# A change to a kernel

A Trainium2 kernel in raw Bass. Each change is traced through the code before it is run; then its result is given, and at the end why.

## The inputs

From the reference program:

~~~python
D_MODEL = 1024
BATCH = 1
SEQ = 256
DEPTH = 1
ROPE_THETA = 500000.0
EPS = 1e-6
Q_BLOCK = 128
A_HEADS = 8
A_KV_HEADS = 2
A_HEAD_DIM = 64
A_ROT_DIM = A_HEAD_DIM // 4
IDX_HEADS = 8
IDX_DIM = 64
IDX_ROT_DIM = IDX_DIM // 4
INDEX_TOPK_MAX = 256
B_HEADS = 8
B_Q_RANK = 256
B_KV_RANK = 128
B_NOPE_DIM = 64
B_ROPE_DIM = 32
B_V_DIM = 64
D_FF = 2816
CONV_WIDTH = 3
A_Q_W = A_HEADS * A_HEAD_DIM
A_KV_W = A_KV_HEADS * A_HEAD_DIM
IDX_Q_W = IDX_HEADS * IDX_DIM
B_OUT_W = B_HEADS * B_V_DIM
IN_SPLITS = [A_Q_W, A_KV_W, A_KV_W, IDX_Q_W, IDX_DIM, IDX_HEADS,
             B_Q_RANK, B_KV_RANK, B_ROPE_DIM, D_MODEL, D_MODEL]
IN_PROJ_W = int(sum(IN_SPLITS))
IN_OFFSETS = [int(o) for o in np.cumsum(IN_SPLITS)[:-1]]
DEPTH_2 = 2
N_MIXERS = 2
N_A_LAYERS = (DEPTH_2 + 1) // 2
N_B_LAYERS = DEPTH_2 // 2
HGRN_EXPAND = 128
HGRN_HEADS = D_MODEL // HGRN_EXPAND
HGRN_FDIM = HGRN_HEADS * HGRN_EXPAND
HGRN_IDIM = D_MODEL // HGRN_HEADS
HGRN_CHUNK = 64
ATTN_HEADS = 8
def setup_inputs(seed=0):
    out = dict(first_inputs(seed))
    for name, value in second_inputs(seed + 1).items():
        if name != "x":
            out[name + "_2"] = value
    return out
def setup_inputs(seed=0):
    import zlib
    import numpy as np
    out = dict(_drawn_inputs(seed))
    spreads = {}
    factors = {'idx_k_norm_g': 3.418,
     'q_a_norm_g': 8.0,
     'kv_a_norm_g': 8.0,
     'norm_ffn_g': 3.147,
     'conv_b': 5.811,
     'norm_mix_2': 3.91,
     'norm_ffn_2': 3.038,
     'hgrn_lb_logits_2': 6.549,
     'hgrn_out_norm_2': 4.887,
     'final_norm_2': 2.829}
    for name, (base, spread) in spreads.items():
        noise = np.random.default_rng([zlib.crc32(name.encode()), seed]).standard_normal(out[name].shape)
        drawn = base * np.exp(spread * noise) if base else spread * noise
        out[name] = __import__('jax').numpy.asarray(drawn.astype(out[name].dtype))
    for name, factor in factors.items():
        out[name] = (out[name] * factor).astype(out[name].dtype)
    return out
~~~

## The kernel

This version passes the check below. Parts that the changes do not touch are left out, as marked.

~~~python
import math
from contextlib import ExitStack
import concourse.bass as bass
import numpy as np
from concourse import mybir
F32 = mybir.dt.float32
F32R = mybir.dt.float32r
I32 = mybir.dt.int32
ALU = mybir.AluOpType
ACT = mybir.ActivationFunctionType
AX_X = mybir.AxisListType.X
P = 128
S = 256
TT = S // P
D = 1024
# ... lines 16 to 30 left out
IN_BLOCKS = ((C_IK, C_G), (C_IQ, C_IK), (C_AQ, C_AK), (C_AK, C_IQ))
GROUP_BANKS = (0, 1, 2, 3, 6, 1, 0, 1, 4, 5, 3, 0, 1)
HALVES = {1: 0, 2: 2, 4: 6, 5: 8, 6: 10, 7: 12, 8: 14}
# ... lines 34 to 39 left out
K_ID, K_BUCKET, K_FREQ, K_END = 0, 128, 128 + BIAS_LEN, 128 + BIAS_LEN + 24
# ... lines 41 to 43 left out
NEAR = 32
# ... lines 45 to 88 left out
    for c0, c1 in IN_BLOCKS:
# ... lines 90 to 135 left out
def build(nc, a, out):
    granules, G = plan_granules()
    RING = 3
    GW = 2048
    QK = (2, 3, 4, 5, 6, 7, 8, 9)
    ahead2 = {16: (8,), 17: (9,), 18: (10,), 19: (11,), 20: (12,), 21: (13, 14), 22: (15,)}
    with ExitStack() as ctx:
        def sb(name, shape, dt=F32):
            return ctx.enter_context(nc.sbuf_tensor(name, shape, dt))
        raw = sb("raw", [P, RING, GW])
        w_hi = sb("w_hi", [P, RING, GW], F32R)
        w_lo = sb("w_lo", [P, RING, GW], F32R)
        x_both = sb("x_both", [P, DC, 2, S], F32R)
        x_hi, x_lo = x_both[:, :, 0, :], x_both[:, :, 1, :]
# ... lines 150 to 152 left out
        xn = sb("xn", [P, TT, D])
        g_final = sb("g_final", [P, D])
        const = sb("const", [P, K_END])
        vcol = sb("vcol", [P, 3, 88])
        stat = sb("stat", [P, 196])
# ... lines 158 to 161 left out
        ps = ctx.enter_context(nc.psum_tensor("ps", [P, 8, 512], F32))
        bias_scratch = nc.dram_tensor("bias_scratch", (COPIES, HEADS, BIAS_LEN), F32, kind="Internal").ap()
        ident = const[:, K_ID:K_ID + P]
# ... lines 165 to 199 left out
        scaled = region(6144, TT, D)
# ... lines 201 to 203 left out
        K = region(2048, HEADS, S)
# ... lines 205 to 215 left out
        v_m = region(4096, TT, D)
# ... lines 217 to 219 left out
        ssq = stat[:, 0:18]
        var = stat[:, 18:36]
        rstd = stat[:, 36:54]
        half_rstd = ssq[:, 0:2]
        ssq6, var6, rstd6 = stat[:, 54:60], stat[:, 60:66], stat[:, 66:72]
        w_idx = stat[:, 72:88]
        top8 = stat[:, 88:104]
        neg_max = stat[:, 108:112]
        row_sum = stat[:, 112:116]
        row_inv = stat[:, 116:120]
        lb = stat[:, 120:128]
        lb_rest = stat[:, 128:136]
# ... lines 232 to 243 stand in the diff
            row_ready half_turned half_hi half_lo grow_in last_gate og_part og_scaled f_half f_sum q_half q_sum
            proj_copied gate_copied ssq6_ready var6_ready rstd6_ready c_scaled idx_ready qk_ready kr_ready
            group_done group_copied uq_part dots_done relu_done relu_used qb_copied qb_ready kv_copied v_copied
            scores_done neg_ready exp_done prob_ready probT_done probT_copied pv_done o_copied
            ohi_ready olo_ready
            up_half up_taken conv_first conv_step conv_done mo_lo ob_lo part_done column_done b_gated a_gated ident_ready masks_ready gated hid_ready hhi_ready hlo_ready
            f_sig f_ready q_ready x_ready pairs_zero pairs_done pairs_used pairs_copied
# ... lines 251 to 253 left out
        raw_in = [ctx.enter_context(nc.semaphore(f"raw_in{i}")) for i in range(RING)]
        x_in = [ctx.enter_context(nc.semaphore(f"x_in{i}")) for i in range(TT)]
        block = ctx.enter_context(nc.Block())
        def granule_views(n):
            name, layer, k0, kc, c0, cols = granules[n]
            dst = raw[:, n % RING, 0:kc * cols].rearrange("p (c n) -> p c n", c=kc)
            return dst, cols
# ... lines 261 to 273 left out
        def half_row(half):
            return slice(512 * half, 512 * half + 512)
# ... lines 276 to 285 left out
        def _(sp):
            def load(n, i=None, step=None):
                name, layer, k0, kc, c0, cols = granules[n]
# ... lines 289 to 292 left out
                if i is None:
                    src = w[k0 * P:(k0 + kc) * P, c0:c0 + cols]
                elif step == "columns":
                    src = w[k0 * P:(k0 + kc) * P, bass.ds(sp.snap(i * 512 + c0), cols)]
                else:
                    src = w[bass.ds(sp.snap(i * 512 + k0 * P), kc * P), c0:c0 + cols]
                dst, _ = granule_views(n)
                src = src.rearrange("(c p) n -> p c n", p=P)
                if n >= RING:
                    sp.wait_ge(s["lo_ready"], more + (n - RING + 1))
                sp.dma_start(dst, src).then_inc(raw_in[n % RING], 16)
            def load_ffn(n0):
                for n in range(n0, n0 + 5):
                    load(n)
                with sp.Fori(0, 3) as i:
                    for j in range(6):
                        load(n0 + 5 + j, i, "columns" if j % 3 < 2 else "rows")
                for n in range(n0 + 23, n0 + 33):
                    load(n)
            for t in range(TT):
                sp.dma_start(h[:, t, :], a["x"][0, P * t:P * t + P, :]).then_inc(x_in[t], 16)
# ... lines 314 to 320 stand in the diff
            taps = a["conv_w"][0].rearrange("j (c p) -> j c p", p=P)
            for j in range(3):
                sp.dma_start(vrow[44 * (j % 2):44 * (j % 2) + 44, 1 + j // 2, :], taps[j]).then_inc(s["taps_in"], 16)
            sp.dma_start(vrow[44:88, 2, :], a["conv_b"][0].rearrange("(c p) -> c p", p=P)).then_inc(s["taps_in"], 16)
            for n in range(RING, G["ffn0"]):
                load(n)
            load_ffn(G["ffn0"])
            for n in range(G["hf"], G["ffn1"]):
                load(n)
            load_ffn(G["ffn1"])
            for n in range(G["mq"], G["ffn2"]):
                load(n)
            load_ffn(G["ffn2"])
            sp.wait_ge(s["out_b"], 1)
            sp.dma_start(out[0, 0:P, 512:D], h[:, 0, 512:D]).then_inc(s["out_done"], 16)
# ... lines 336 to 342 stand in the diff
            then = Chain(pool, s["pool_step"])
            def power(src, dst, ready, n, signal):
                w = src.shape[1]
                pool.wait_ge(ready, n)
                pool.tensor_tensor(dst, src, minus_half[:, 0:w], ALU.pow).then_inc(signal, 1)
            pool.dma_start(pos_i[:, :], a["positions"][0].rearrange("(t p) -> p t", p=P), allow_slow_non_contiguous=True).then_inc(s["pos_in"], 16)
            pool.dma_start(table[0:NBUCKET, :], a["rel_bias_table_2"]).then_inc(s["table_in"], 16)
            pool.wait_ge(s["setup"], 2)
            def inverse_rms(m):
                for t in range(TT):
                    c = 2 * m + t
                    power(var[:, c:c + 1], rstd[:, c:c + 1], s["var_ready"], c + 1, s["rstd_ready"])
            inverse_rms(0)
            pool.wait_ge(s["hi_ready"], 1)
            pool.dma_start(const[:, K_BUCKET:K_END], a["const"][:, K_BUCKET:K_END]).then_inc(s["shapes_in"], 16)
            pool.dma_start(posrow_i, a["positions"][0].partition_broadcast(P)).then_inc(s["posrow_in"], 16)
            pool.dma_start(g_ik, a["idx_k_norm_g"][0].partition_broadcast(P)).then_inc(s["gain_in"], 16)
# ... lines 360 to 385 left out
            pool.dma_start(g_final[:, :], a["norm_final_g"].partition_broadcast(P)).then_inc(s["final_in"], 16)
# ... lines 387 to 393 left out
            for t in range(TT):
                power(var[:, 6 + t:7 + t], rstd[:, 6 + t:7 + t], s["var_ready"], 6 + 2 * t, s["rstd_ready"])
                if t == 0:
                    n = G["hf"]
                    pool.wait_ge(s["row_ready"], step(3, 0, 1))
                    pool.wait_ge(s["hi_ready"], n + 1)
                    pool.wait_ge(s["lo_ready"], n)
                    pool.tensor_tensor(w_lo[:, n % RING, :], raw[:, n % RING, :], f32(w_hi[:, n % RING, :]), ALU.subtract).then_inc(s["lo_ready"], 1)
            for t in range(TT):
                power(var[:, 4 + t:5 + t], rstd[:, 4 + t:5 + t], s["var_ready"], 8, s["rstd_ready"])
            for t in range(TT):
                pool.wait_ge(s["rstd_ready"], 7 + t)
                pool.wait_ge(s["scaled_done"], 2 * t + 2)
                pool.wait_ge(s["ssq_ready"], 6 + 2 * t)
# ... lines 408 to 429 left out
        def _(act):
            then = Chain(act, s["act_step"])
            def hi(n, i=None):
                more, turns = (0, 0) if i is None else (6 * i, 32 * i)
                _, _, _, kc, _, cols = granules[n]
                act.wait_ge(raw_in[n % RING], turns + 16 * (n // RING + 1))
                if n >= RING:
                    act.wait_ge(s["products_done"], more + (n - RING + 1))
                act.activation(w_hi[:, n % RING, 0:kc * cols], raw[:, n % RING, 0:kc * cols], ACT.Copy).then_inc(s["hi_ready"], 1)
            def hi_of(*ns):
                for n in ns:
                    hi(n)
            def first_operand_hi(c0, c1):
                for c in range(c0, c1):
                    if c % 2 == 0:
                        act.wait_ge(s["xt_done"], c // 2 + 1)
                    act.activation(x_hi[:, c, :], ps[:, c // 2, 256 * (c % 2):256 * (c % 2) + 256], ACT.Copy,
                                   scale=vcol[:, 0, V_MIX1 + c:V_MIX1 + c + 1]).then_inc(s["xhi_ready"], 1)
            def operand_hi(k, t, half, scale=1.0):
                act.wait_ge(s["half_turned"], step(k, t, half))
                act.activation(x_hi[:, 4 * half:4 * half + 4, P * t:P * t + P],
                               ps[:, turned(k, t, half), :].rearrange("p (a b) -> p a b", a=4), ACT.Copy, scale=scale).then_inc(s["half_hi"], 1)
            def square(m, t, c):
# ... lines 453 to 456 left out
                act.activation(xn[:, t, half_row(c)], h[:, t, half_row(c)], ACT.Square, accum_out=acc).then_inc(
                    s["ssq_ready" if c else "half_ready"], 1)
            def units(first, count, psum_scores, copy_o, extra):
                def exps(u):
                    act.wait_ge(s["neg_ready"], u + 1)
                    for j in range(2):
                        src, dst = psum_scores(u, j)
                        ins = act.activation(dst, src, ACT.Exp, scale=1.0,
                                             bias=neg_max[:, 2 * (u % 2) + j:2 * (u % 2) + j + 1],
                                             accum_out=row_sum[:, 2 * (u % 2) + j:2 * (u % 2) + j + 1])
# ... lines 467 to 473 left out
                for u in range(first, first + count):
                    if u + 1 < first + count:
# ... lines 476 to 479 left out
                    n, dst = prob_T_of(u)
                    act.activation(dst, ps[:, u % 2, 0:n], ACT.Copy).then_inc(s["probT_copied"], 1)
                    extra(u)
                output(first + count - 1)
# ... lines 484 to 489 left out
            act.activation(stat[:, 158:159], minus_half[:, 0:1], ACT.Square).then_inc(s["warmed"], 1)
            act.dma_start(const[:, K_ID:K_ID + P], a["const"][:, K_ID:K_ID + P]).then_inc(s["const_in"], 16)
            act.dma_start(vrow[V_MIX1:V_MIX1 + 8, 0, :], a["norm_mix_g"].rearrange("l (c p) -> (l c) p", p=P)).then_inc(s["mix_in"], 16)
            for r, name in ((V_LB, "hgrn_lb_logits_2"), (V_CQ, "q_a_norm_g"), (V_CKV, "kv_a_norm_g")):
                v = a[name]
                v = v.rearrange("l (c p) -> (l c) p", p=P)
                act.dma_start(vrow[r:r + v.shape[0], 0, :], v).then_inc(s["small_in"], 16)
# ... lines 497 to 510 stand in the diff
            def copy_proj(b):
                c0, c1 = IN_BLOCKS[b]
                act.wait_ge(s["products_done"], 2 * b + 2)
                bank = 4 + 2 * (b % 2)
                act.wait_ge(s["rstd_ready"], 2)
                for t in range(TT):
                    ins = act.activation(proj[:, t, c0:c1], ps[:, bank + t, 0:c1 - c0], ACT.Copy, scale=rstd[:, t:t + 1])
                ins.then_inc(s["proj_copied"], 1)
            def copy_gate(b, last, bank):
                act.wait_ge(s["products_done"], last + 1)
                act.wait_ge(s["gate_scale"], 1)
                for t in range(TT):
                    ins = act.activation(gates[:, t, 512 * b:512 * b + 512], ps[:, bank + t, :], ACT.Tanh, scale=half_rstd[:, t:t + 1])
                ins.then_inc(s["gate_copied"], 1)
            def group(n, dst, src, scale=1.0):
                act.wait_ge(s["group_done"], n + 1)
                act.activation(dst, src, ACT.Copy, scale=scale).then_inc(s["group_copied"], 1)
# ... lines 528 to 535 left out
            act.activation(ident_r[:, :], ident, ACT.Copy).then_inc(s["ident_ready"], 1)
# ... lines 537 to 552 left out
            act.activation(vcol[:, 0, 8:V_END], ps[:, 3, 184:176 + V_END], ACT.Copy).then_inc(s["taps_done"], 1)
            act.wait_ge(s["bias_ps"], 1)
            act.activation(bias_row[:, :], ps[0:HEADS, 2, 0:BIAS_LEN], ACT.Copy).then_inc(s["bias_sb"], 1)
# ... lines 556 to 603 left out
            def copy_o1(u):
                t, j = u % 2, (u % 8) // 2
                dst = (hid_hi if u < 8 else o_T if u < 12 else x_hi)[:, j, P * t:P * t + P]
# ... lines 607 to 652 left out
            def ffn(n0, f):
# ... lines 654 to 658 left out
                def conv_start(p, half, i=None):
# ... lines 660 to 662 left out
                    for ft in (2 * half, 2 * half + 1):
                        col = 22 * half + 2 * p + ft % 2
                        c = col if i is None else i * 4 + col
                        last = vcol[:, 2, c:c + 1] if i is None else vcol[:, 2, bass.ds(c, 1)]
# ... lines 667 to 773 left out
            def copy_block(b):
                bank = 4 + 2 * (b % 2)
                act.wait_ge(s["products_done"], nf + 8 + 2 * b + 2)
                c = 512 * (b % 2)
                dst = (inp if b < 2 else ogate)[:, :, c:c + 512]
# ... lines 779 to 831 left out
            def copy_qk(i):
                n = nm + QK[i]
                act.wait_ge(s["products_done"], n + 1)
                dst = (km_T if i % 2 else qm_T)[:, 2 * (i // 2):2 * (i // 2) + 2, :].rearrange("p a b -> p (a b)")
                act.activation(dst, ps[:, 6 + i % 2, :], ACT.Copy, scale=1.0 if i % 2 else MOBA_SCALE).then_inc(s["mqk_copied"], 1)
            def copy_v(b):
                if b == 0:
                    act.wait_ge(s["products_done"], nm + 2)
                    act.activation(v_m[:, :, 0:512], ps[:, 0:2, :], ACT.Copy).then_inc(s["mv_copied"], 1)
                    return
                for t in range(TT):
                    act.wait_ge(s["mv_part"] if t == 0 else s["products_done"], 1 if t == 0 else nm + 12)
                    act.activation(v_m[:, t, 512:D], ps[:, 6 + t, :], ACT.Copy).then_inc(s["mv_copied"], 1)
# ... lines 845 to 847 left out
            def first_exps(u):
                act.wait_ge(s["neg_ready"], u + 1)
                for j in range(2):
                    src, dst = scores2(u, j)
                    ins = act.activation(dst, src, ACT.Exp, scale=1.0, bias=neg_max[:, j:j + 1], accum_out=row_sum[:, j:j + 1])
                ins.then_inc(s["exp_done"], 1)
            def copy_o2(u):
                t, j = (u - 16) % 2, (u - 16) // 2
                dst = (hid_hi if j < 2 else x_hi)[:, 2 * j:2 * j + 2, P * t:P * t + P]
                act.activation(dst,
                               ps[:, 4 + u % 2, 0:256].rearrange("p (a b) -> p a b", a=2), ACT.Copy).then_inc(s["mo_hi"], 1)
# ... lines 859 to 864 left out
            hi(nm + 6)
            copy_qk(2)
            first_exps(16)
            hi(nm + 7)
            copy_qk(3)
            def fill_work2(u):
                for n in ahead2.get(u, ()):
                    hi(nm + n)
# ... lines 873 to 878 left out
            ffn(G["ffn2"], 2)
            def scale_half(t):
                act.wait_ge(s["rstd_ready"], 17 + t)
                act.wait_ge(s["half_scaled"], t + 1)
                act.activation(h[:, t, 0:512], scaled[:, t, 0:512], ACT.Copy, scale=rstd[:, 16 + t:17 + t]).then_inc(s["out_a"], 1)
            for t in range(TT):
# ... lines 885 to 891 stand in the diff
            act.dma_start(out[0, P:S, 0:512], h[:, 1, 0:512]).then_inc(s["out_done"], 16)
        @block.vector
        def _(dve):
            then = Chain(dve, s["dve_step"])
            def lo(n, i=None):
                _, _, _, kc, _, cols = granules[n]
                sl = slice(0, kc * cols)
                dve.wait_ge(s["hi_ready"], (n + 1) if i is None else 6 * i + (n + 1))
                dve.tensor_tensor(w_lo[:, n % RING, sl], raw[:, n % RING, sl], f32(w_hi[:, n % RING, sl]), ALU.subtract).then_inc(s["lo_ready"], 1)
# ... lines 901 to 903 left out
            def first_operand_lo(c0, c1):
                for c in range(c0, c1):
                    if c < 2:
                        dve.wait_ge(s["first_x"], c + 1)
                    else:
                        dve.wait_ge(s["xhi_ready"], 2 * (c // 2))
                    dve.scalar_tensor_tensor(x_lo[:, c, :], ps[:, c // 2, 256 * (c % 2):256 * (c % 2) + 256],
                                             vcol[:, 0, V_MIX1 + c:V_MIX1 + c + 1], f32(x_hi[:, c, :]),
                                             ALU.mult, ALU.subtract).then_inc(s["xlo_ready"], 1)
            def operand_lo(k, t, half, scale=1.0):
                dve.wait_ge(s["half_hi"], step(k, t, half))
                at = (slice(None), slice(4 * half, 4 * half + 4), slice(P * t, P * t + P))
                dve.scalar_tensor_tensor(x_lo[at], ps[:, turned(k, t, half), :].rearrange("p (a b) -> p a b", a=4), scale,
                                         f32(x_hi[at]), ALU.mult, ALU.subtract).then_inc(s["half_lo"], 1)
            def variance(m, t):
                c = 2 * m + t
                dve.wait_ge(s["ssq_ready"], c + 1)
                dve.tensor_scalar(var[:, c:c + 1], ssq[:, c:c + 1], 1.0 / D, EPS, ALU.mult, ALU.add).then_inc(s["var_ready"], 1)
            def half_variance(m, t):
                col = 2 * m + t
                dve.wait_ge(s["half_ready"], HALVES[m] + t + 1)
                then(dve.tensor_scalar(var_half[:, col:col + 1], ssq_half[:, col:col + 1], 1.0 / D, EPS, ALU.mult, ALU.add))
                dve.wait_ge(s["ssq_ready"], col + 1)
                dve.scalar_tensor_tensor(var[:, col:col + 1], ssq[:, col:col + 1], 1.0 / D, var_half[:, col:col + 1],
                                         ALU.mult, ALU.add).then_inc(s["var_ready"], 1)
            def scale_rows(k, m, t):
                col = 2 * m + t
                dve.wait_ge(s["rstd_ready"], col + 1)
# ... lines 932 to 936 left out
            def add(t, c, bank):
                hv = h[:, t, half_row(c)]
                return dve.tensor_tensor(hv, ps[:, bank, :], hv, ALU.add).then_inc(s["h_added"], 1)
            def add_columns(n0, bank):
                dve.wait_ge(s["products_done"], n0 + 2)
                dve.tensor_tensor(h[:, :, 0:512], ps[:, bank:bank + 2, :], h[:, :, 0:512], ALU.add).then_inc(s["h_added"], 2)
# ... lines 943 to 956 left out
            def out_adds(n0, parts, bank):
                def adds(t):
                    dve.wait_ge(s["part_done"] if t == 0 else s["products_done"], parts if t == 0 else n0 + 4)
                    add(t, 1, bank + t)
                return adds
            def down_ready(n_last, parts, t, c):
                if t == 0:
                    dve.wait_ge(s["part_done" if c else "column_done"], parts if c else 1 if parts == 4 else 2)
                elif c == 0:
# ... lines 966 to 969 left out
                def adds(t):
                    for c in range(2):
                        down_ready(n_last, parts, t, c)
                        add(t, c, 4 + 2 * c + t)
                return adds
            dve.memset(blank, 0.0).then_inc(s["blank"], 1)
# ... lines 976 to 984 stand in the diff
            for c in range(2):
# ... lines 986 to 993 stand in the diff
                variance(0, t)
            lo(3)
            dve.wait_ge(s["rstd_ready"], 2)
            dve.tensor_scalar(half_rstd, rstd[:, 0:2], 0.5, None, ALU.mult).then_inc(s["gate_scale"], 1)
            dve.wait_ge(s["ssq6_ready"], 1)
            dve.tensor_scalar(var6[:, 0:2], ssq6[:, 0:2], 1.0 / HD, EPS, ALU.mult, ALU.add)
# ... lines 1000 to 1002 left out
            dve.wait_ge(s["pos_in"], 16)
            dve.wait_ge(s["warmed"], 1)
            then(dve.tensor_copy(pos_col, pos_i[:, :]))
            dve.wait_ge(s["shapes_in"], 16)
# ... lines 1007 to 1010 left out
            then(ins)
# ... lines 1012 to 1030 left out
            dve.wait_ge(s["gain_in"], 16)
# ... lines 1032 to 1035 left out
            dve.wait_ge(s["posrow_in"], 16)
# ... lines 1037 to 1150 left out
            def lo_half(n, half):
                _, _, _, kc, _, cols = granules[n]
# ... lines 1153 to 1248 left out
            def ffn(n0, f):
# ... lines 1250 to 1255 left out
                def conv_taps(p, half, i=None):
# ... lines 1257 to 1259 left out
                    for tap in range(2):
                        back = 2 - tap
                        for ft in (2 * half, 2 * half + 1):
                            c = 44 * tap + 22 * half + 2 * p + ft % 2
                            w = vcol[:, 1, c:c + 1] if i is None else vcol[:, 1, bass.ds(i * 4 + c, 1)]
                            dst = conv[:, par, ft, :]
# ... lines 1266 to 1379 left out
            def sum_halves(dst, j, ready, signal):
                dve.wait_ge(s[ready], j + 1)
                v = dst[:, 2 * j:2 * j + 2, :]
                sums = fq_sums(j if dst is K else 4 + j)
# ... lines 1384 to 1446 left out
            def gain_gate(t, c):
                v = ogate[:, t, half_row(c)]
                dve.tensor_tensor(v, v, g_row[:, half_row(c)], ALU.mult).then_inc(s["og_scaled"], 1)
            def gate_rows(t, half):
                dve.scalar_tensor_tensor(xn[:, t, half_row(half)], ps[:, t + 2 * half, :], rstd[:, 8 + t:9 + t],
                                         ogate[:, t, half_row(half)], ALU.mult, ALU.mult).then_inc(s["row_ready"], 1)
# ... lines 1453 to 1459 left out
            dve.wait_ge(s["rstd_ready"], 9)
# ... lines 1461 to 1467 left out
            dve.wait_ge(s["rstd_ready"], 10)
# ... lines 1469 to 1485 left out
            def output_lo(u):
                t, j = (u - 16) % 2, (u - 16) // 2
                dve.wait_ge(s["mo_hi"], u - 15)
                dst = slice(P * t, P * t + P)
                hi_part, lo_part = (hid_hi, hid_lo) if j < 2 else (x_hi, x_lo)
                dve.tensor_tensor(lo_part[:, 2 * j:2 * j + 2, dst], ps[:, 4 + u % 2, 0:256].rearrange("p (a b) -> p a b", a=2),
                                  f32(hi_part[:, 2 * j:2 * j + 2, dst]), ALU.subtract).then_inc(s["mo_lo"], 1)
# ... lines 1493 to 1496 left out
            lo(nm + 15)
            output_lo(23)
            no = G["mout"]
            def mout_adds(t):
                for c in range(2):
                    dve.wait_ge(s["part_done"] if t == 0 else s["products_done"], 9 + c if t == 0 else no + 3 + c)
# ... lines 1503 to 1528 stand in the diff
            scale_by_gain(0)
# ... lines 1530 to 1539 stand in the diff
            hid_parts = ((hid_hi, w_hi), (hid_hi, w_lo), (hid_lo, w_hi))
            def split_ready(n, i=None):
                pe.wait_ge(s["lo_ready"], (n + 1) if i is None else 6 * i + (n + 1))
            def token_product(n, chunks, bank, first, last, ops=parts, i=None, ready=None, part=None, by_tile=False):
                if part != 1:
                    split_ready(n, i)
                _, _, _, kc, _, cols = granules[n]
# ... lines 1547 to 1565 stand in the diff
            def token_tile(n, t, chunks, bank, first, last, ops=parts, ready=None, signals=(), between={}, by_column=False):
                split_ready(n)
                _, _, _, kc, _, cols = granules[n]
                wide = cols // 512
                order = [(kk, c) for c in range(wide) for kk in range(kc)] if by_column else [(kk, c) for kk in range(kc) for c in range(wide)]
                for at, (kk, c) in enumerate(order):
                    for turn in between.get(at, ()):
                        turn_half(*turn)
                    if ready and c == 0:
                        ready(t, chunks + kk)
                    w0 = kk * cols + 512 * c
                    for q, (x, w) in enumerate(ops):
                        ins = pe.matmul(ps[:, bank + 2 * c + t, :], x[:, chunks + kk, P * t:P * t + P], w[:, n % RING, w0:w0 + 512],
                                        start=(first and kk == 0 and q == 0), stop=(last and kk == kc - 1 and q == 2))
# ... lines 1580 to 1584 left out
            def feature_product(n, bank, i=None, ready=None):
# ... lines 1586 to 1606 left out
            def feature_high(n, banks, t, ready=None, f_turns={}):
                pe.wait_ge(s["hi_ready"], n + 1)
# ... lines 1609 to 1623 left out
            def stage_by_feature(n, k_turn, free=None, turns_after=2):
                ready = operand_ready(k_turn)
# ... lines 1626 to 1639 left out
            def keep_busy(bank, count, operand):
                for _ in range(count):
                    pe.matmul(ps[:, bank, 0:P], operand, operand, start=True, stop=True)
            def turn_x(t):
                pe.wait_ge(x_in[t], 16)
                for c in range(DC):
                    ins = pe.transpose(ps[:, c // 2, 256 * (c % 2) + P * t:256 * (c % 2) + P * t + P], h[:, t, P * c:P * c + P], ident)
                    if t == 1 and c % 2 == 1:
                        ins.then_inc(s["xt_done"], 1)
            def first_ready(c, low):
                if low:
                    pe.wait_ge(s["xlo_ready"], c + 1)
                else:
                    pe.wait_ge(s["first_x"] if c < 2 else s["xhi_ready"], c + 1 if c < 2 else c - 1)
            def turn_half(k, t, half):
                pe.wait_ge(s["row_ready"], step(k, t, half))
                for c in range(4):
                    ins = pe.transpose(ps[:, turned(k, t, half), P * c:P * c + P], xn[:, t, 512 * half + P * c:512 * half + P * c + P], ident)
                ins.then_inc(s["half_turned"], 1)
            def operand_ready(k):
                def ready(t, c):
                    if c % 4 == 0:
                        pe.wait_ge(s["half_lo"], step(k, t, c // 4))
                return ready
# ... lines 1664 to 1690 stand in the diff
                        ins = pe.matmul(ps[:, 4 + t, 0:cols], x_hi[:, chunks + k, P * t:P * t + P], w_lo[:, n % RING, cols * k:cols * k + cols],
                                        start=False, stop=(n == 1 and k == kc - 1))
                ins.then_inc(s["products_done"], 1)
            first_product(0, 0)
            first_product(1, 4)
            in_block(1, 0)
            pe.wait_ge(s["taps_in"], 16 * 4)
            for g in range(2):
                ins = pe.transpose(ps[:, 3, 88 * g:88 * g + 88], vrow[0:88, 1 + g, :], ident[0:88, 0:88])
            pe.wait_ge(s["small_in"], 16 * 3)
            pe.transpose(ps[:, 3, 176:176 + V_END], vrow[0:V_END, 0, :], ident[0:V_END, 0:V_END]).then_inc(s["taps_T"], 1)
            pe.wait_ge(s["table_in"], 16)
            pe.wait_ge(s["setup"], 2)
            pe.wait_ge(s["shapes_in"], 16)
# ... lines 1705 to 1707 left out
            def turn_group(n, pieces):
                for i, piece in enumerate(pieces):
                    ins = pe.transpose(ps[0:piece.shape[1], GROUP_BANKS[n], P * i:P * i + P], piece, ident)
# ... lines 1711 to 1866 left out
            for t in range(TT):
                for c in range(2):
                    token_tile(ba + c, t, 0, 2 * c, True, True, signals=(3,) if t == 0 else (),
                               between={2: [(1, 0, c)]} if t == 1 else {},
                               ready=out_ready if c == 0 else None)
            def out_product(n0, bank0, bank1, k, early, late):
                ready = operand_ready(k)
# ... lines 1874 to 1885 left out
            def ffn(n0, f, k_turn):
# ... lines 1887 to 1896 left out
                def first_down_high_first(n):
                    for x, w in ((hid_hi, w_hi), (hid_hi, w_lo), (hid_lo, w_hi)):
# ... lines 1899 to 1905 left out
                        for kk in range(2):
                            for t in range(TT):
                                for c in range(2):
                                    w0 = D * kk + 512 * c
# ... lines 1910 to 1912 left out
                def last_down_high_first(p, n):
# ... lines 1914 to 1916 left out
                    for x, w in ((hid_hi, w_hi), (hid_lo, w_hi), (hid_hi, w_lo)):
# ... lines 1918 to 1921 left out
                        for c in range(2):
                            for kk in range(2):
                                w0 = D * kk + 512 * c
# ... lines 1925 to 1966 left out
            def products(level):
                if level >= 1:
                    pe.wait_ge(s["x_ready"], level)
                if level < 6:
                    n, first, apart, bank = NEAR, range(0, P, NEAR), 0, level % 2
                    if level >= 2:
                        pe.wait_ge(s["pairs_used"], level - 1)
                elif level == 6:
                    n, first, apart, bank = NEAR, (0, 64), NEAR, 2
                else:
                    n, first, apart, bank = 64, (0,), 64, 0
# ... lines 1978 to 1988 left out
            for n in range(8):
                if n in (0, 2):
                    pe.wait_ge(s["q_sum"], 2 if n == 0 else 3)
                block_n, bank = n // 2, 4 + 2 * (n // 2 % 2)
# ... lines 1993 to 2012 left out
            def values(t):
                for head in range(HEADS):
                    dst = ps[:, t + 2 * (head // 4), P * (head % 4):P * (head % 4) + P]
                    cols = slice(P * head, P * head + P)
# ... lines 2017 to 2057 left out
            def scores2(u):
# ... lines 2059 to 2061 left out
                for hh in range(2):
                    head = 2 * j + hh
                    dst = ps[:, 2 + u % 2, n * hh:n * hh + n]
# ... lines 2065 to 2126 left out
~~~

## The check

Each version is built for the chip and then run in the instruction-level simulator with its race detector on. The run must end, and the outputs must be finite and agree with the reference within bounds. A version can fail by a data race, a semaphore race, a deadlock, NaN or inf, wrong values, a read of memory that it has not written, or a refusal by the build. The simulator fills memory that was never written with NaN and refuses most reads of bytes that still belong to an earlier tile.

## Change 1, to the kernel above

~~~diff
--- before.py
+++ after.py
@@ -232,12 +232,13 @@
         lb_tmp = stat[:, 136:152]
         minus_half = stat[:, 152:158]
         pos_col = stat[:, 158:160]
+        ssq_third = stat[:, 104:105]
         ssq_half, var_half = stat[:, 160:178], stat[:, 178:196]
         trig = sb("trig", [P, 2, TT, 24])
         ang = sb("ang", [P, 4, TT * 24])
         pos_i = sb("pos_i", [P, TT], I32)
         table = sb("table", [NBUCKET + 1, HEADS])
-        names = """small_in mix_in first_in first_hi first_lo gate_scale first_x taps_in pos_in posrow_in const_in shapes_in gain_in table_in masks_in final_in final2_in bias_out bias_in out_done
+        names = """small_in mix_in first_in second_in first_hi first_lo gate_scale first_x taps_in pos_in posrow_in const_in shapes_in gain_in table_in masks_in final_in final2_in bias_out bias_in out_done
             setup blank warmed vrow_T vcol_done taps_T taps_done bias_ps bias_sb trig_ready
             hi_ready lo_ready products_done
             ssq_ready var_ready rstd_ready  xt_done xhi_ready xlo_ready h_added scaled_done h_final last_added half_scaled half_ready out_a out_b
@@ -314,7 +315,8 @@
             first = a["w_in"][0].rearrange("(c p) n -> p c n", p=P)
             dst, cols = granule_views(0)
             c0 = granules[0][4]
-            sp.dma_start(dst[:, 0:2, :], first[:, 0:2, c0:c0 + cols]).then_inc(s["first_in"], 16)
+            for k in range(2):
+                sp.dma_start(dst[:, k, :], first[:, k, c0:c0 + cols]).then_inc(s["second_in" if k else "first_in"], 16)
             sp.dma_start(dst[:, 2:4, :], first[:, 2:4, c0:c0 + cols]).then_inc(raw_in[0], 16)
             for n in range(1, RING):
                 load(n)
@@ -336,7 +338,7 @@
             sp.wait_ge(s["out_a"], 1)
             sp.dma_start(out[0, 0:P, 0:512], h[:, 0, 0:512]).then_inc(s["out_done"], 16)
             sp.wait_ge(s["out_b"], 2)
-            sp.dma_start(out[0, P:S, 512:D], h[:, 1, 512:D]).then_inc(s["out_done"], 16)
+            sp.dma_start(out[0, P:S, 512:D], scaled[:, 1, 512:D]).then_inc(s["out_done"], 16)
             sp.wait_ge(s["out_done"], 64)
         @block.gpsimd
         def _(pool):
@@ -497,14 +499,21 @@
             act.wait_ge(s["vrow_T"], 1)
             act.activation(vcol[:, 0, 0:8], ps[:, 4, 0:8], ACT.Copy).then_inc(s["vcol_done"], 1)
             act.wait_ge(s["vcol_done"], 1)
-            first_cols = 2 * granules[0][5]
-            act.wait_ge(s["first_in"], 16)
-            act.activation(w_hi[:, 0, 0:first_cols], raw[:, 0, 0:first_cols], ACT.Copy).then_inc(s["first_hi"], 1)
+            first_cols = granules[0][5]
+            def first_piece(n, k0, k1, ready, count, signal):
+                act.wait_ge(ready, count)
+                piece = slice(first_cols * k0, first_cols * k1)
+                act.activation(w_hi[:, n, piece], raw[:, n, piece], ACT.Copy).then_inc(signal, 1)
             first_operand_hi(2, 4)
-            act.wait_ge(raw_in[0], 16)
-            act.activation(w_hi[:, 0, first_cols:2 * first_cols], raw[:, 0, first_cols:2 * first_cols], ACT.Copy).then_inc(s["hi_ready"], 1)
-            first_operand_hi(4, 8)
-            hi_of(1, 2)
+            first_piece(0, 0, 1, s["first_in"], 16, s["first_hi"])
+            first_piece(0, 1, 2, s["second_in"], 16, s["first_hi"])
+            first_operand_hi(4, 6)
+            first_piece(0, 2, 3, raw_in[0], 16, s["first_hi"])
+            first_piece(0, 3, 4, raw_in[0], 16, s["hi_ready"])
+            first_operand_hi(6, 8)
+            first_piece(1, 0, 2, raw_in[1], 16, s["first_hi"])
+            first_piece(1, 2, 4, raw_in[1], 16, s["hi_ready"])
+            hi(2)
             for t in range(TT):
                 act.wait_ge(x_in[t], 16)
                 act.activation(xn[:, t, :], h[:, t, :], ACT.Square, accum_out=ssq[:, t:t + 1]).then_inc(s["ssq_ready"], 1)
@@ -885,7 +894,12 @@
                 act.wait_ge(s["last_added"], 2 * t + 1)
                 act.activation(xn[:, t, 0:512], h[:, t, 0:512], ACT.Square, accum_out=ssq_half[:, t:t + 1]).then_inc(s["half_ready"], 1)
                 act.wait_ge(s["last_added"], 2 * t + 2)
-                act.activation(xn[:, t, 512:D], h[:, t, 512:D], ACT.Square, accum_out=ssq[:, 16 + t:17 + t]).then_inc(s["ssq_ready"], 1)
+                if t == 1:
+                    act.activation(xn[:, 1, 512:768], h[:, 1, 512:768], ACT.Square, accum_out=ssq_third).then_inc(s["half_ready"], 1)
+                    act.wait_ge(s["last_added"], 5)
+                    act.activation(xn[:, 1, 768:D], h[:, 1, 768:D], ACT.Square, accum_out=ssq[:, 17:18]).then_inc(s["ssq_ready"], 1)
+                else:
+                    act.activation(xn[:, 0, 512:D], h[:, 0, 512:D], ACT.Square, accum_out=ssq[:, 16:17]).then_inc(s["ssq_ready"], 1)
             scale_half(0)
             scale_half(1)
             act.wait_ge(s["out_a"], 2)
@@ -976,9 +990,9 @@
             dve.memset(minus_half, -0.5).then_inc(s["setup"], 1)
             dve.memset(table[NBUCKET:NBUCKET + 1, :], -FAR).then_inc(s["setup"], 1)
             first_cols = 2 * granules[0][5]
-            def first_lo(half, ready):
+            def first_lo(half, ready, count):
                 sl = slice(first_cols * half, first_cols * half + first_cols)
-                dve.wait_ge(ready, 1)
+                dve.wait_ge(ready, count)
                 return dve.tensor_tensor(w_lo[:, 0, sl], raw[:, 0, sl], f32(w_hi[:, 0, sl]), ALU.subtract)
             dve.wait_ge(s["vcol_done"], 1)
             dve.wait_ge(s["xt_done"], 1)
@@ -986,8 +1000,8 @@
                 dve.tensor_scalar(x_hi[:, c, :], ps[:, 0, 256 * c:256 * c + 256], vcol[:, 0, V_MIX1 + c:V_MIX1 + c + 1], None,
                                   ALU.mult).then_inc(s["first_x"], 1)
             first_operand_lo(0, 4)
-            first_lo(0, s["first_hi"])
-            first_lo(1, s["hi_ready"]).then_inc(s["lo_ready"], 1)
+            first_lo(0, s["first_hi"], 2)
+            first_lo(1, s["hi_ready"], 1).then_inc(s["lo_ready"], 1)
             first_operand_lo(4, 8)
             lo_of(1, 2)
             for t in range(TT):
@@ -1503,26 +1517,26 @@
                     add(t, c, (6, 2)[c] + t)
             border(7, 7, G["ffn2"], mout_adds)
             ffn(G["ffn2"], 2)
-            def add_last(t, c):
-                if (t, c) == (1, 1):
+            def add_last(t, c, part=None):
+                if (t, c) == (1, 1) and part == 1:
                     dve.wait_ge(s["products_done"], G["end"])
                 else:
                     dve.wait_ge(s["part_done"], 2 * t + c + 11)
-                hv = h[:, t, 512 * c:512 * c + 512]
-                dve.tensor_tensor(hv, ps[:, 4 + 2 * c + t, :], hv, ALU.add).then_inc(s["last_added"], 1)
+                hv = h[:, 1, 768:D] if part == 1 else h[:, t, half_row(c)]
+                sums = ps[:, 0, 0:256] if part == 1 else ps[:, 4 + 2 * c + t, :]
+                dve.tensor_tensor(hv, sums, hv, ALU.add).then_inc(s["last_added"], 1)
             def last_variance(t):
                 dve.wait_ge(s["half_ready"], HALVES[8] + t + 1)
                 then(dve.tensor_scalar(var_half[:, t:t + 1], ssq_half[:, t:t + 1], 1.0 / D, EPS, ALU.mult, ALU.add))
+                if t == 1:
+                    dve.wait_ge(s["half_ready"], HALVES[8] + 3)
+                    then(dve.scalar_tensor_tensor(var_half[:, 1:2], ssq_third, 1.0 / D, var_half[:, 1:2], ALU.mult, ALU.add))
                 dve.wait_ge(s["ssq_ready"], 17 + t)
                 dve.scalar_tensor_tensor(var[:, 16 + t:17 + t], ssq[:, 16 + t:17 + t], 1.0 / D, var_half[:, t:t + 1],
                                          ALU.mult, ALU.add).then_inc(s["var_ready"], 1)
             def scale_by_gain(t):
                 dve.wait_ge(s["last_added"], 2 * t + 1)
                 dve.tensor_tensor(scaled[:, t, 0:512], h[:, t, 0:512], g_final[:, 0:512], ALU.mult).then_inc(s["half_scaled"], 1)
-            def finish(t):
-                dve.wait_ge(s["rstd_ready"], 17 + t)
-                dve.scalar_tensor_tensor(h[:, t, 512:D], h[:, t, 512:D], rstd[:, 16 + t:17 + t], g_final[:, 512:D],
-                                         ALU.mult, ALU.mult).then_inc(s["out_b"], 1)
             dve.wait_ge(s["final2_in"], 16)
             add_last(0, 0)
             add_last(0, 1)
@@ -1530,10 +1544,17 @@
             add_last(1, 0)
             last_variance(0)
             scale_by_gain(1)
-            add_last(1, 1)
-            finish(0)
+            add_last(1, 1, 0)
+            dve.wait_ge(s["last_added"], 4)
+            add_last(1, 1, 1)
+            dve.wait_ge(s["last_added"], 5)
+            dve.tensor_tensor(scaled[:, 1, 512:D], h[:, 1, 512:D], g_final[:, 512:D], ALU.mult).then_inc(s["half_scaled"], 1)
             last_variance(1)
-            finish(1)
+            dve.wait_ge(s["rstd_ready"], 17)
+            dve.scalar_tensor_tensor(h[:, 0, 512:D], h[:, 0, 512:D], rstd[:, 16:17], g_final[:, 512:D], ALU.mult, ALU.mult).then_inc(s["out_b"], 1)
+            dve.wait_ge(s["half_scaled"], 3)
+            dve.wait_ge(s["rstd_ready"], 18)
+            dve.tensor_scalar(scaled[:, 1, 512:D], scaled[:, 1, 512:D], rstd[:, 17:18], None, ALU.mult).then_inc(s["out_b"], 1)
         @block.tensor
         def _(pe):
             parts = ((x_hi, w_hi), (x_hi, w_lo), (x_lo, w_hi))
@@ -1547,19 +1568,19 @@
                 wide = (cols + 511) // 512
                 ks = {None: range(kc), 0: range(kc // 2), 1: range(kc // 2, kc)}[part]
                 if by_tile:
-                    order = [(kk, t, c) for t in range(TT) for c in range(wide) for kk in ks]
+                    order = [(kk, t, c, 0, 512) for t in range(TT) for c in range(wide) for kk in ks if (t, c) != (1, 1)]
+                    order += [(kk, 1, 1, 256 * v, 256) for v in range(2) for kk in ks]
                 else:
-                    order = [(kk, t, c) for kk in ks for t in range(TT) for c in range(wide)]
-                for kk, t, c in order:
+                    order = [(kk, t, c, 0, min(512, cols - 512 * c)) for kk in ks for t in range(TT) for c in range(wide)]
+                for kk, t, c, v0, n_c in order:
                     if ready and t == 0:
                         ready(chunks + kk)
-                    w0 = kk * cols + 512 * c
-                    n_c = min(512, cols - 512 * c)
+                    w0 = kk * cols + 512 * c + v0
                     for q, (x, w) in enumerate(ops):
-                        ins = pe.matmul(ps[:, bank + 2 * c + t, 0:n_c], x[:, chunks + kk, P * t:P * t + P],
+                        ins = pe.matmul(ps[:, 0 if v0 else bank + 2 * c + t, 0:n_c], x[:, chunks + kk, P * t:P * t + P],
                                         w[:, n % RING, w0:w0 + n_c],
-                                        start=(first and kk == 0 and q == 0), stop=(last and kk == kc - 1 and q == 2))
-                    if by_tile and kk == kc - 1 and (t, c) != (TT - 1, wide - 1):
+                                        start=((first or v0 > 0) and kk == 0 and q == 0), stop=(last and kk == kc - 1 and q == 2))
+                    if by_tile and kk == kc - 1 and (t, c, v0) != (TT - 1, wide - 1, 256):
                         ins.then_inc(s["part_done"], 1)
                 if part != 0:
                     ins.then_inc(s["products_done"], 1)
@@ -1664,27 +1685,27 @@
             pe.wait_ge(s["blank"], 1)
             keep_busy(7, 9, blank)
             pe.wait_ge(s["const_in"], 16)
-            keep_busy(7, 4, ident)
             turn_x(0)
             pe.wait_ge(s["mix_in"], 16)
             pe.transpose(ps[:, 4, 0:8], vrow[0:8, 0, :], ident[0:8, 0:8]).then_inc(s["vrow_T"], 1)
             turn_x(1)
-            keep_busy(7, 2, ident)
+            keep_busy(7, 4, ident)
             def in_block(b, k):
                 token_product(2 * b + k, 4 * k, 4 + 2 * (b % 2), k == 0, k == 1)
             def first_product(n, chunks):
                 _, _, _, kc, _, cols = granules[n]
-                for k0 in (0, 2):
-                    if n == 0 and k0 == 0:
-                        pe.wait_ge(s["first_hi"], 1)
-                    else:
+                for k in range(kc):
+                    if n == 0 and k < 3:
+                        pe.wait_ge(s["first_hi"], k + 1)
+                    elif n == 1 and k == 0:
+                        pe.wait_ge(s["first_hi"], 4)
+                    elif k >= 2:
                         pe.wait_ge(s["hi_ready"], n + 1)
                     for x in (x_hi, x_lo):
-                        for k in (k0, k0 + 1):
-                            first_ready(chunks + k, x is x_lo)
-                            for t in range(TT):
-                                pe.matmul(ps[:, 4 + t, 0:cols], x[:, chunks + k, P * t:P * t + P], w_hi[:, n % RING, cols * k:cols * k + cols],
-                                          start=(n == 0 and k == 0 and x is x_hi), stop=False)
+                        first_ready(chunks + k, x is x_lo)
+                        for t in range(TT):
+                            pe.matmul(ps[:, 4 + t, 0:cols], x[:, chunks + k, P * t:P * t + P], w_hi[:, n % RING, cols * k:cols * k + cols],
+                                      start=(n == 0 and k == 0 and x is x_hi), stop=False)
                 split_ready(n)
                 for k in range(kc):
                     for t in range(TT):
~~~

### Trace

**Step 1, the hunks in order.**
- Views and names: adds `ssq_third = stat[:, 104:105]` and the semaphore `second_in`.
- SP head: the first half of granule 0 becomes two DMAs, on `first_in` and `second_in`.
- SP tail: the last quarter of the output now comes from `scaled[:, 1, 512:D]`.
- ACT head: `first_piece` copies parts of `w_hi[:, 0]` and `w_hi[:, 1]`, signalling `first_hi` or `hi_ready`, between `first_operand_hi` calls.
- ACT tail: the t=1 second square is split at column 768, using `half_ready`, `last_added` 5 and `ssq_ready`.
- DVE head: `first_lo` takes a count.
- DVE tail: `add_last` gains `part`, `last_variance` takes a third sum, and row tile 1 is finished through `scaled`.
- PE `token_product`: the `by_tile` order splits (t,c)=(1,1) into bank 7 columns 0:256 and bank 0 columns 0:256.
- PE head: warm-up matmuls move, and `first_product` walks one chunk at a time.

**Step 2, input DMAs.** Chunk k of granule 0 is written by `first_in` for k=0, by `second_in` for k=1, and by `raw_in[0]` for k=2,3. ACT waits for 16 on the matching semaphore before each piece. Each semaphore has one DMA in flight at this point: the next load into slot 0 (n=3) waits for `lo_ready` 1. Later `hi(3)` wants `raw_in[0]` at 32, which is unchanged. The list of names is below the 256 semaphores on the core, of which some are reserved, even with a generous allowance for the left-out lines.

**Step 3, does `first_hi` count match its waiters?** ACT issues:
- piece(0,0,1): `first_hi` 1
- piece(0,1,2): `first_hi` 2
- piece(0,2,3): `first_hi` 3
- piece(0,3,4): `hi_ready` 1
- piece(1,0,2): `first_hi` 4
- piece(1,2,4): `hi_ready` 2
- `hi(2)`: `hi_ready` 3

For n=0, PE waits for `first_hi` 1, 2, 3 at k=0, 1, 2. At k=3 the branch `elif k >= 2` gives `hi_ready` 1. For n=1, k=0 waits for `first_hi` 4, k=1 has no wait but lies in the same piece, and k=2,3 wait for `hi_ready` 2. All increments come from one engine, whose queue the Trainium skill's PSUM page calls strict FIFO, so no other increment can meet a wait. Granules 0 and 1 belong to the same block with four chunks each, so `first_cols` suits both.

**Step 4, DVE lows.** `first_lo(0, s["first_hi"], 2)` reads chunks 0 and 1, both copied by count 2, with both DMAs waited for by ACT beforehand. `first_lo(1, s["hi_ready"], 1)` reads chunks 2 and 3; chunk 2's copy signals `first_hi` 3 and stands ahead of chunk 3's on the same engine. Is that enough? ACT is in order, and `copy_proj` likewise signals two activations with one increment on the last. `lo_of(1, 2)` waits for `hi_ready` 2, which follows both pieces of granule 1. This holds.

**Step 5, a cycle or bank clash at the head?** `first_operand_hi(2,4)` gives `xhi_ready` 2, `(4,6)` gives 4 and `(6,8)` gives 6. DVE waits for `2 * (c // 2)`: 2 for bank 1, 4 for bank 2, 6 for bank 3. So each bank is read by DVE only after ACT has left it. PE has finished all of `turn_x(1)` before `first_product`, so `xt_done` never waits on products. PE's chunk 4 wants `xhi_ready` 3, which comes from ACT with no wait on PE products. There is no cycle. PE's first write of bank 4 follows `first_hi` 1, which follows ACT's `vcol` read of that bank. `start` is true only for n=0, k=0, `x_hi`, once per bank 4 and 5. The warm-up in bank 7 needs `ident`, and `const_in` is waited for before it.

**Step 6, the split product.** The last granule has cols 1024 and kc 2. The order is (t,c) = (0,0), (0,1), (1,0), each over kk 0,1; then v0=0 over kk 0,1; then v0=256 over kk 0,1. `w0` for v0=256, kk=1 is 1024+512+256 = 1792, ending at 2048: in bounds. Increments of `part_done` fall at (0,0), (0,1), (1,0) and (1,1,0). The earlier mixer waits for 9 and 10, so these are 11, 12, 13 and 14, as `2 * t + c + 11` asks. The final matmul increments `products_done`.

The `by_tile` call itself is left out. Could another ffn use it? `down_ready` uses `column_done` and two `part_done` values per ffn, and the final waits began at 11, which fits use only at the end.

**Step 7, are the sums complete?** Bank 7 columns 256:512 hold all earlier granules' sums but not the last. `add_last(1, 1, 0)` adds the whole bank, and `add_last(1, 1, 1)` adds `ps[:, 0, 0:256]` to `h[:, 1, 768:D]`. Bank 0 starts with `(first or v0 > 0) and kk == 0 and q == 0`, so it holds only the last granule's part. The sum is complete. Columns 256:512 get no matmul with `stop`; the PSUM page says that on hardware `last_mm` has no observable effect and a synchronised partial read is allowed.

**Step 8, bank clash or stale reader?** DVE reads bank 7 after count 14 while PE writes bank 0: different banks. Bank 0's former users are the ffn's feature products. Their reads feed the hidden operand, and the v0=256 matmuls come after kk=0 and 1 of the hidden operand have already been consumed. The exact waits are in left-out lines, so this is closed only by dataflow.

**Step 9, the end's counts.** `last_added` runs 1 to 5. ACT waits 1, 2, 3, 4, squares 512:768, then waits 5 and squares 768:D. DVE's second add touches 768:D only, disjoint from ACT's 512:768 read, and is preceded by its own wait for 4. `half_ready` is 14+1, +2, +3, and `last_variance(1)` waits for 16 then 17. `ssq_ready` is 17 and 18. `var_half[:, 1:2]` is read back only after `then`. Column 104 lies between `top8` (88:104) and `neg_max` (108:112) and is written before it is read.

**Step 10, `scaled`.** DVE waits for `last_added` 5, writes `scaled[:, 1, 512:D]` with `half_scaled` 3, and waits for 3 before rescaling it in place. ACT's waits for 1 and 2 still mean `scale_by_gain(0)` and `(1)`. What else could lie under that region? All PE products are done before that write. The definition of `region` is left out, but the name is used without `f32(...)`, as fp32. `out_b` 1 is tile 0 in `h` after `rstd_ready` 17, and `out_b` 2 is tile 1 in `scaled` after 18; SP reads them in that order. DVE's write to `h[:, 0, 512:D]` follows ACT's square through `rstd_ready`. ACT's squares never wait for `half_scaled`, so `last_variance(1)` cannot deadlock.

**Step 11, weighing.** No fault is found. The riskiest new access is the PE write to bank 0, with its readers in unseen lines. The consumed hidden operand orders it, and `pe.matmul(ps[:, 0 if v0 else ...` comes last in the order. The split sum is closed by the 256-column add from bank 0. The forecast is a pass.

Verdict before the run: it passes the check (chance of passing: 88 in 100).

### Result

The version passed the check. It also gave the right result on a Trainium2 chip.

## Why change 1 passed

A near version failed with a data race:

~~~text
PsumBankConflict: PSUM bank conflict (core 0): DVE READ(ps) and the earlier PE WRITE(ps) both use PSUM bank 7, partitions 0-31, and nothing orders them: the earlier instruction is PE instruction #5740 and engine DVE is only synchronized with PE instructions through #5734.
Prior Instruction I-8905 :  PE Matmult out=[dt.float32@ps_set+3840:[[4096, 128], [1, 256]]] in=[dt.float32r@w_hi_set+5888:[[6144, 128], [1, 256]], dt.float32r@hid_lo_set+384:[[1024, 128], [1, 128]]] start_tensor_calc=False stop_tensor_calc=True tile_size=(128, 128) tile_position=(0, 0)  update:S[products_done]++1
[cut]
~~~

From that version to this one:

~~~diff
--- before.py
+++ after.py
@@ -1523,7 +1523,7 @@
                 else:
                     dve.wait_ge(s["part_done"], 2 * t + c + 11)
-                v0, n = (0, 512) if part is None else (256 * part, 256)
-                hv = h[:, t, 512 * c + v0:512 * c + v0 + n]
-                dve.tensor_tensor(hv, ps[:, 4 + 2 * c + t, v0:v0 + n], hv, ALU.add).then_inc(s["last_added"], 1)
+                hv = h[:, 1, 768:D] if part == 1 else h[:, t, half_row(c)]
+                sums = ps[:, 0, 0:256] if part == 1 else ps[:, 4 + 2 * c + t, :]
+                dve.tensor_tensor(hv, sums, hv, ALU.add).then_inc(s["last_added"], 1)
             def last_variance(t):
                 dve.wait_ge(s["half_ready"], HALVES[8] + t + 1)
@@ -1546,4 +1546,5 @@
             scale_by_gain(1)
             add_last(1, 1, 0)
+            dve.wait_ge(s["last_added"], 4)
             add_last(1, 1, 1)
             dve.wait_ge(s["last_added"], 5)
@@ -1577,7 +1578,7 @@
                     w0 = kk * cols + 512 * c + v0
                     for q, (x, w) in enumerate(ops):
-                        ins = pe.matmul(ps[:, bank + 2 * c + t, v0:v0 + n_c], x[:, chunks + kk, P * t:P * t + P],
+                        ins = pe.matmul(ps[:, 0 if v0 else bank + 2 * c + t, 0:n_c], x[:, chunks + kk, P * t:P * t + P],
                                         w[:, n % RING, w0:w0 + n_c],
-                                        start=(first and kk == 0 and q == 0), stop=(last and kk == kc - 1 and q == 2 and not (by_tile and (t, c, v0) == (1, 1, 0))))
+                                        start=((first or v0 > 0) and kk == 0 and q == 0), stop=(last and kk == kc - 1 and q == 2))
                     if by_tile and kk == kc - 1 and (t, c, v0) != (TT - 1, wide - 1, 256):
                         ins.then_inc(s["part_done"], 1)
~~~

The change lets DVE add part of output tile (1, 1) while PE still multiplies the last 256 columns. The code is safe because the late piece leaves bank 7: `ps[:, 0 if v0 else bank + 2 * c + t, 0:n_c]`, opened afresh by `start=((first or v0 > 0) and kk == 0 and q == 0)`. `add_last(1, 1, 0)` waits for `part_done` 14 and reads all of bank 7. `add_last(1, 1, 1)` waits for `products_done` and adds `ps[:, 0, 0:256]` to `h[:, 1, 768:D]`, so the sum is whole.

The near version wrote the late piece at `v0:v0 + n_c` of the old bank. Its message names `ps` offset 3840 = 7·512 + 256, and weights offset 5888 = 2·2048 + 1792, the kk = 1 piece. DVE was synchronized through #5734. The two kk with three operand pairs make six further matmuls, ending at #5740. The DVE read is likely `add_last(1, 1, 0)`, since part 1 waits for `products_done`.

The deciding rule, in the message and the Trainium skill's PSUM page, is that two engines must be kept apart by bank and quadrant; disjoint columns do not help.

The trace in hindsight. The forecast was right. Steps 7 and 8 decided it: partial sums split over two banks, and DVE on bank 7 while PE writes bank 0. Step 6's inferred 1024 columns, two chunks and start 1792 agree with the near version's message.

Step 5 is false in "PE's first write of bank 4 follows `first_hi` 1". The first is `pe.transpose(ps[:, 4, 0:8], ...)`, before that wait; what follows `first_hi` 1 is the first product.

Step 8, and step 11's "The consumed hidden operand orders it", rested on left-out waits over bank 0's earlier readers. Step 6's single use of `by_tile` and step 10's region layout were also unseen. The pass settles these for the checker; the chip run gave right values.

To carry over. When a change lets one engine read part of a matmul result before the rest is finished, check that the remaining matmuls write another PSUM bank or quadrant, not merely other columns, or wait until the read is done. If they start a new sum there, check that both partial sums are added once.
